# A change to a kernel

A Trainium2 kernel in Tile for eight cores. Each change is traced through the code before it is run; then its result is given, and at the end why.

## The inputs

From the reference program:

~~~python
D_MODEL = 1024
BATCH = 1
SEQ = 128
DEPTH = 1
DEC_BATCH = 1
DEC_SEQ = 2048
PAST_LEN = 128
GRID_W = 64
N_HEADS = 4
HEAD_DIM = 64
V_DIM = 2 * HEAD_DIM
QK_WIDTH = N_HEADS * 2 * HEAD_DIM
ATTN_WIDTH = N_HEADS * V_DIM
CONV_WIDTH = D_MODEL - ATTN_WIDTH
CONV_K = 3
IN_WIDTH = 2 * QK_WIDTH + ATTN_WIDTH + 3 * CONV_WIDTH
D_FF = -(-8 * D_MODEL // (3 * 256)) * 256
ROPE_THETA = 10000.0
Q_BLOCK = 128
EPS = 1e-6
ATTN_SCALE = HEAD_DIM ** -0.5
kernel_name = "hybrid_diffattn_shortconv_dit_step"
_drawn_inputs = setup_float32
def setup_float32(seed: int = 0) -> dict:
    key = jax.random.key(0)
    ks = jax.random.split(key, 24)
    f32 = jnp.float32
    nrm = lambda k, s, sc: jax.random.normal(k, s, f32) * sc
    gain = lambda k, s: 1.0 + 0.1 * jax.random.normal(k, s, f32)
    return {
        "x_prompt": nrm(ks[0], (BATCH, SEQ, D_MODEL), 1.0),
        "x_sample": nrm(ks[1], (DEC_BATCH, DEC_SEQ, D_MODEL), 1.0),
        "cache_k": nrm(ks[2], (DEC_BATCH, DEPTH, PAST_LEN, N_HEADS, 2 * HEAD_DIM), 1.0),
        "cache_v": nrm(ks[3], (DEC_BATCH, DEPTH, PAST_LEN, N_HEADS, V_DIM), 1.0),
        "c": nrm(ks[4], (DEC_BATCH, D_MODEL), 1.0),
        "c_ctx": nrm(ks[5], (D_MODEL,), 1.0),
        "w_ada": nrm(ks[6], (DEPTH, D_MODEL, 6 * D_MODEL), 0.5 * D_MODEL ** -0.5),
        "b_ada": nrm(ks[7], (DEPTH, 6 * D_MODEL), 0.02),
        "g_attn_pre": gain(ks[8], (DEPTH, D_MODEL)),
        "g_attn_post": gain(ks[9], (DEPTH, D_MODEL)),
        "g_ffn_pre": gain(ks[10], (DEPTH, D_MODEL)),
        "g_ffn_post": gain(ks[11], (DEPTH, D_MODEL)),
        "w_in": nrm(ks[12], (DEPTH, D_MODEL, IN_WIDTH), D_MODEL ** -0.5),
        "conv_w": nrm(ks[13], (DEPTH, CONV_K, CONV_WIDTH), CONV_K ** -0.5),
        "conv_b": nrm(ks[14], (DEPTH, CONV_WIDTH), 0.02),
        "lambda_q1": nrm(ks[15], (DEPTH, HEAD_DIM), 0.1),
        "lambda_k1": nrm(ks[16], (DEPTH, HEAD_DIM), 0.1),
        "lambda_q2": nrm(ks[17], (DEPTH, HEAD_DIM), 0.1),
        "lambda_k2": nrm(ks[18], (DEPTH, HEAD_DIM), 0.1),
        "g_subln": gain(ks[19], (DEPTH, V_DIM)),
        "w_out": nrm(ks[20], (DEPTH, D_MODEL, D_MODEL), D_MODEL ** -0.5),
        "w_ffn_in": nrm(ks[21], (DEPTH, D_MODEL, 2 * D_FF), D_MODEL ** -0.5),
        "w_ffn_out": nrm(ks[22], (DEPTH, D_FF, D_MODEL), D_FF ** -0.5),
    }
def setup_float32(seed=0):
    import zlib
    import numpy as np
    out = dict(_drawn_inputs(seed))
    spreads = {}
    factors = {'cache_k': 8.0,
     'cache_v': 8.0,
     'conv_b': 27.271,
     'lambda_q1': 7.626,
     'lambda_k1': 8.0,
     'lambda_q2': 8.0,
     'lambda_k2': 200.0,
     'g_subln': 3.471}
    for name, (base, spread) in spreads.items():
        noise = np.random.default_rng([zlib.crc32(name.encode()), seed]).standard_normal(out[name].shape)
        drawn = base * np.exp(spread * noise) if base else spread * noise
        out[name] = __import__('jax').numpy.asarray(drawn.astype(out[name].dtype))
    for name, factor in factors.items():
        out[name] = (out[name] * factor).astype(out[name].dtype)
    return out
def setup_inputs():
    return {k: jnp.asarray(v).astype(jnp.bfloat16) for k, v in setup_float32(0).items()}
~~~

## The kernel

This version passes the check below. Parts that the changes do not touch are left out, as marked.

~~~python
import math
from contextlib import ExitStack
import numpy as np
import ml_dtypes
import concourse.bass as bass
import concourse.tile as tile
from concourse import mybir
AF = mybir.ActivationFunctionType
OP = mybir.AluOpType
AX = mybir.AxisListType
BF = mybir.dt.bfloat16
F32 = mybir.dt.float32
EPS = 1e-6
GROUPS = [list(range(8))]
D = 1024
NH = 4
NQ = 276
L_MIN, L_MAX = 1e-20, 1e30
LAMBDA_INIT = 0.8 - 0.6 * math.exp(0.0)
def input_shard_spec():
    ax = ("core_a", "core_b", "hbm")
    return {
        "w_ada": (None, ax, None),
        "c": (None, ax),
        "c_ctx": (ax,),
    }
# ... lines 27 to 47 left out
def _consts():
    c = np.zeros((128, 384), np.float32)
    c[:, 0:128] = np.eye(128)
    for i in range(128):
        if i % 32 < 16:
            c[i + 16, 128 + i] = -1.0
        else:
            c[i - 16, 128 + i] = 1.0
    c[:, 256:384] = 1.0
    return c.astype(ml_dtypes.bfloat16)
def _consts32():
    c = np.zeros((128, 4), np.float32)
    for p in range(16):
        c[p, p % 2] = 1.0
    for p in range(128):
        c[p, 2] = 1.0 if (p // 16) % 2 == 0 else 0.0
        c[p, 3] = 0.0 if (p // 16) % 2 == 0 else -1.0
    return c
def kernel(tc, ins, outs):
    nc = tc.nc
    consts = (nc.inline_tensor(_tables(), "rot_tab"), nc.inline_tensor(_consts(), "cst_bf"), nc.inline_tensor(_consts32(), "cst_f32"))
    with tc.sbuf_pool(name="keep", bufs=1) as keep:
        flag = keep.tile([1, 1], mybir.dt.int32, name="flag")
        _layer(tc, ins, outs, consts, flag, False)
        bad = nc.values_load(flag[:], min_val=0, max_val=1)
        with tc.If(bad != 0, preferred_fallthrough_block=False):
            _layer(tc, ins, outs, consts, None, True)
def _layer(tc, ins, outs, consts, flag, safe):
    nc = tc.nc
    V, S, T, P = nc.vector, nc.scalar, nc.tensor, nc.gpsimd
    SP = P if safe else nc.sync
    ET = mybir.EngineType
    xs_d = ins["x_sample"][0]
    xp_d = ins["x_prompt"][0]
    w_in = ins["w_in"][0].rearrange("(k p) n -> p k n", p=128)
    w_out = ins["w_out"][0].rearrange("(k p) n -> p k n", p=128)
    w_f1 = ins["w_ffn_in"][0].rearrange("(k p) n -> p k n", p=128)
    w_f2 = ins["w_ffn_out"][0].rearrange("(k p) n -> p k n", p=128)
    tab_d, cst_d, c32_d = consts
    with ExitStack() as es:
        big = es.enter_context(tc.sbuf_pool(name="big", bufs=1))
        sm = es.enter_context(tc.sbuf_pool(name="sm", bufs=1))
        wk = es.enter_context(tc.sbuf_pool(name="wk", bufs=2))
        ps = es.enter_context(tc.psum_pool(name="ps", bufs=1))
        ms1 = ExitStack()
        ms1.enter_context(tc.manual_schedule())
        def bt(shape, dt, off, name):
            return big.tile(shape, dt, offset=off, name=name)
        def after(a, b):
            tc.add_manual_dep(a.ins, b.ins.name, mybir.DependencyInfo(mybir.DependencyClass.Sync, mybir.DependencyReason.DATA), reason="gate")
        def order(a, b):
            tc.add_manual_dep(a.ins, b.ins.name, mybir.DependencyInfo(mybir.DependencyClass.NoSync, mybir.DependencyReason.DATA), reason="order")
        def ps_s():
            return ps.tile([128, 2, 512], F32, name="S", tag="S", bufs=2)
        def ps_m():
            return ps.tile([128, 512], F32, name="mm", tag="mm", bufs=2)
        def bf8(pt):
            return pt[:].bitcast(BF).rearrange("p (k t) -> p k t", k=8)
        A0, B0, C0, D0, E0, F0 = 0, 24576, 49152, 83200, 128256, 173312
        class Region:
            def __init__(self, lo, hi):
                self.p, self.hi = lo, hi
            def tile(self, shape, dt, name):
                n = 4 if dt == F32 else 2
                for d in shape[1:]:
                    n *= d
                t = big.tile(shape, dt, offset=self.p, name=name)
                self.p += (n + 31) // 32 * 32
                assert self.p <= self.hi, (name, self.p, self.hi)
                return t
        RE = Region(E0 + 32768, E0 + 45056)
        RD = Region(D0 + 39232, E0)
        RA = Region(A0 + 16384, B0)
        RX = Region(A0 + 16384, B0)
# ... lines 122 to 127 left out
        V_all = bt([128, 8, 2, 4, 130], BF, C0 + 17408, "V_all")
        wada = bt([128, 6144], BF, D0, "wada")
        xs = bt([128, 2, 1024], BF, D0 + 12288, "xs")
        xh = bt([20, 1024], BF, D0 + 12288 + 4096, "xh")
# ... lines 132 to 136 left out
        t1s = [RF1.tile([128, 256], BF, f"t1_{i}") for i in range(2)]
        t2s = [RF1.tile([128, 256], BF, f"t2_{i}") for i in range(2)]
        kbs = [RF1.tile([128, 274], BF, f"kb_{i}") for i in range(2)]
        junkt = [RD.tile([128, 1024], BF, f"junk{i}") for i in range(2)]
        kmine = RE.tile([128, 4, 272], BF, "kmine")
        vmine = RE.tile([128, 2, 4, 130], BF, "vmine")
        vpm = RE.tile([16, 512], BF, "vpm")
        VP = RE.tile([128, 512], BF, "VP")
        par = RE.tile([128, 128], BF, "par")
        kcr = RE.tile([128, 4, 128], BF, "kcr")
        lamr = RE.tile([1, 4, 64], BF, "lamr")
        cst = sm.tile([128, 384], BF, name="cst")
        ident, perm, ones = cst[:, 0:128], cst[:, 128:256], cst[:, 256:384]
        c32 = sm.tile([128, 4], F32, name="c32")
        sel = sm.tile([16, 2], BF, name="sel")
        fmine = sm.tile([2, 64], BF, name="fmine")
        fall = sm.tile([16, 64], BF, name="fall")
        tab = bt([128, 514], BF, F0 + 7488, "tab")
        msk = sm.tile([128, 2], BF, name="msk")
        cond = sm.tile([128, 2], BF, name="cond")
        vc = sm.tile([128, 4, 130], BF, name="vc")
        uT = sm.tile([128, 8, NQ], BF, name="uT")
        xT = sm.tile([128, 8, 4, 68], BF, name="xT")
        catT = sm.tile([128, 8, 4, 68], BF, name="catT")
        qz = sm.tile([128, 4, 2, 2, 128], BF, name="qz")
        qpz = RE.tile([128, 4, 128], BF, "qpz")
        epsb = sm.tile([128, 1], F32, name="epsb")
        V.memset(epsb[:], EPS)
        warm = bt([128, 256], BF, F0 + 6400, "warm")
        V.memset(warm[:], 0.0)
        SP.dma_start(cond[:, 0:1], ins["c"][0].unsqueeze(1))
        SP.dma_start(cond[:, 1:2], ins["c_ctx"][:].unsqueeze(1))
        XQ = P if safe else S
        pid_x = XQ.partition_id()
        for a in range(2):
            SP.dma_start(wada[:, 1024 * a:1024 * a + 1024], ins["w_ada"][0, :, 1024 * a:1024 * a + 1024])
            XQ.dma_start(xs[:, a, :], xs_d[bass.ds(pid_x * 256 + 128 * a, 128), :])
        S.preload_act_table_set("natural_log_exp_and_others")
        pid_s = SP.partition_id()
        SP.dma_start(xh[2:18, :], xp_d[bass.ds(pid_s * 16, 16), :])
        SP.dma_start(xh[0:1, :], xs_d[bass.ds((pid_s * 256 + 2047) % 2048, 1), :])
        SP.dma_start(xh[1:2, :], xs_d[bass.ds((pid_s * 256 + 256) % 2048, 1), :])
        SP.dma_start(xh[18:19, :], xp_d[bass.ds((pid_s * 16 + 127) % 128, 1), :])
        SP.dma_start(xh[19:20, :], xp_d[bass.ds((pid_s * 16 + 16) % 128, 1), :])
        SP.dma_start(wkvq[:, :, 512:768], w_in[:, :, 512:768])
        P.dma_start(cst[:], cst_d[:])
        prow = {}
        rows = 0
        plist = []
        for nm, n in (("b_ada", 48), ("g_attn_pre", 8), ("g_attn_post", 8), ("g_ffn_pre", 8), ("g_ffn_post", 8),
                      ("conv_w", 12), ("conv_b", 4), ("g_subln", 1)):
            prow[nm] = rows
            src = ins[nm][0]
            if nm == "conv_w":
                src = src.rearrange("a (r f) -> (a r) f", f=128)
            elif nm == "g_subln":
                src = src.unsqueeze(0)
            else:
                src = src.rearrange("(r f) -> r f", f=128)
            plist.append((rows, n, src))
            rows += n
        nrow = rows
        for r0, n, src in plist[0:2]:
            P.dma_start(par[r0:r0 + n, :], src)
        P.dma_start(c32[:], c32_d[:])
        parB = RE.tile([64, 128], BF, "parB")
        e1 = sm.tile([128, 2], F32, name="e1")
        S.activation(e1[:], cond[:], AF.Exp, scale=-1.0)
        V.tensor_scalar(e1[:], e1[:], 1.0, None, OP.add)
        V.reciprocal(e1[:], e1[:])
        sil = sm.tile([128, 2], BF, name="sil")
        o_sil = V.tensor_tensor(sil[:], e1[:], cond[:], OP.mult)
        def rstd_cols(out, ss, n, scale):
            t = wk.tile(list(out.shape), F32, name="lnt", tag="lnt", bufs=2)
            S.activation(t[:], ss, AF.Ln, bias=epsb[0:n, :], scale=scale)
            return S.activation(out, t[:], AF.Exp, scale=-0.5)
        ces = ExitStack()
        cc = ces.enter_context(tc.collective(replica_groups=GROUPS, sems=6, shared_outs=[G1[:], G2[:], K_all[:], V_all[:], VP[:], fall[:]]))
        def heat(n):
            pw = ps.tile([128, 2, 129], F32, name="acc", tag="acc", bufs=2)[:].rearrange("p a b -> p (a b)")
            for _ in range(n):
                T.matmul(pw[:, 0:256], lhsT=warm[:, 0:128], rhs=warm[:], start=True, stop=True)
        ss = sm.tile([128, 3], F32, name="ss")
        rst = sm.tile([128, 3], F32, name="rst")
# ... lines 221 to 226 left out
        def xn_stat(i, eng):
            n = 128 if i < 2 else 20
            if eng is S:
                q_ = S.activation(junkt[1][0:n, :], xsrc[i], AF.Square, accum_out=ss[0:n, i:i + 1])
            else:
                q_ = V.scalar_tensor_tensor(jk0[0:n, :], xsrc[i], 1.0, xsrc[i], OP.mult, OP.mult, accum_out=ss[0:n, i:i + 1])
            return q_
        def xn_rstd(i):
            n = 128 if i < 2 else 20
            rstd_cols(rst[0:n, i:i + 1], ss[0:n, i:i + 1], n, 1.0 / D)
        def xn_fin(i):
            n = 128 if i < 2 else 20
            V.tensor_scalar(xns[i][0:n, :], xsrc[i], rst[0:n, i:i + 1], None, OP.mult)
        V.memset(vmine[:, :, :, 128:130], 1.0)
        heat(10)
        xn_stat(0, V)
        gp1 = []
        for a in range(2):
            pt = ps_s()
            for b in range(2):
                c0 = 1024 * a + 512 * b
                T.matmul(pt[0:2, b, :], lhsT=sil[:], rhs=wada[:, c0:c0 + 512], start=True, stop=True)
                gp1.append(S.copy(part1[:, c0:c0 + 512], pt[0:2, b, :]))
        i1 = cc.remote_dma_broadcast_einops(G1[:], part1[:], remote_sem=cc.sems[0], repeat="R p f -> S (R p) f")
        xn_stat(1, V)
        xn_rstd(0)
        xn_fin(0)
        ph = ps_m()
        phb = bf8(ph)
        for k in range(8):
            T.transpose(phb[:, k, 0:20], xh[:, 128 * k:128 * k + 128], ident[0:20, 0:20])
        S.activation(sqh[:], phb[:, :, 0:20], AF.Square)
        heat(3)
        for r0, n, src in plist[2:]:
            P.dma_start(parB[r0 - 56:r0 - 56 + n, :], src)
        def gated(dst, src, g):
            d = SP.dma_start(dst, src)
            if g is not None:
                after(d, g)
            return d
        gated(wkvq[:, :, 768:1024], w_in[:, :, 768:1024], gp1[-1])
        SP.dma_start(tab[:], tab_d[bass.ds(pid_s, 1)].squeeze(0))
        SP.dma_start(wkvq[:, :, 1024:1536], w_in[:, :, 1024:1536])
        SP.dma_start(wkvq[:, :, 0:512], w_in[:, :, 0:512])
        SP.dma_start(wada[:, 2048:6144], ins["w_ada"][0, :, 2048:6144])
        def xn_tr(i):
            n = 128
            pt = ps_m()
            pb = bf8(pt)
            for k in range(8):
                T.transpose(pb[:, k, 0:n], xns[i][0:n, 128 * k:128 * k + 128], ident[0:n, 0:n])
            return lambda: V.tensor_copy(xnT[:, :, 128 * i:128 * i + n], pb[:, :, 0:n])
        xn_rstd(1)
        xn_fin(1)
        V.tensor_copy(xhT[:], phb[:, :, 0:20])
        V.tensor_copy(xT[:, :, :, 64:68], phb[:, :, 2:18].rearrange("p k (q t) -> p k q t", q=4))
        V.tensor_copy(sel[:], c32[0:16, 0:2])
        xn_tr(0)()
        pn_ = ps.tile([128, 2, 129], F32, name="acc", tag="acc", bufs=2)
        for k in range(8):
            T.matmul(pn_[:, 0, 0:20], lhsT=ones, rhs=sqh[:, k, :], start=(k == 0), stop=(k == 7))
        rstd_cols(rh[:], pn_[:, 0, 0:20], 128, 1.0 / D)
        ev1 = xn_tr(1)
        V.tensor_tensor(xnT[:, :, 256:276], xhT[:], rh[:].unsqueeze(1).to_broadcast([128, 8, 20]), OP.mult)
        parT = sm.tile([128, 112], F32, name="parT")
        ev1()
        pp = ps_m()
        T.transpose(pp[:, 0:28].bitcast(BF), par[0:56, :], ident[0:56, 0:56])
        V.tensor_copy(parT[:, 0:56], pp[:, 0:28].bitcast(BF))
        def pcol(nm, i=0, n=1):
            return parT[:, prow[nm] + i:prow[nm] + i + n]
        def gather_mod(G, n, b0, name):
            md = sm.tile([128, n, 2], F32, name=name)
            pt = ps_m()
            for i in range(n):
                T.matmul(pt[:, 2 * i:2 * i + 2], lhsT=G[:, 128 * i:128 * i + 128], rhs=sel[:], start=True, stop=True)
            V.tensor_tensor(md[:], pt[:, 0:2 * n].rearrange("p (n c) -> p n c", c=2),
                            parT[:, b0:b0 + n].unsqueeze(2).to_broadcast([128, n, 2]), OP.add)
            return md
        cc.wait_inc(cc.sems[0], i1, acquire=[G1[:]])
        md1 = gather_mod(G1, 16, 0, "md1")
        heat(3)
        Aat = sm.tile([128, 8, 2], F32, name="Aat")
        gb = parT[:, prow["g_attn_pre"]:prow["g_attn_pre"] + 8].unsqueeze(2).to_broadcast([128, 8, 2])
        V.scalar_tensor_tensor(Aat[:], md1[:, 8:16, :], 1.0, gb, OP.add, OP.mult)
        up = bt([128, 8, 18], F32, F0 + 6912, "up")
# ... lines 313 to 320 left out
        def proj(out, w, col, ncol):
            for k in range(8):
                T.matmul(out, lhsT=w[:, k, col:col + 128], rhs=uT[:, k, 0:ncol], start=(k == 0), stop=(k == 7))
        def proj4(col, fin, hook=None):
            def rot(h):
                kb = kbs[h % 2]
                t1, t2 = t1s[h % 2], t2s[h % 2]
                pr = ps_m()
                T.matmul(pr[:, 0:256], lhsT=perm, rhs=kb[:, 0:256], start=True, stop=True)
                V.tensor_tensor(t1[:], kb[:, 0:256], tab[:, 0:256], OP.mult)
                V.tensor_tensor(t2[:], pr[:, 0:256], tab[:, 256:512], OP.mult)
                return fin(h, t1, t2, kb)
            for h in range(4):
                pk = ps_s()
                proj(pk[:, 0, 0:274], wkvq, col + 128 * h, 274)
                S.copy(kbs[h % 2][:], pk[:, 0, 0:274])
# ... lines 337 to 342 left out
        def fin_k(h, t1, t2, kb):
            S.copy(kmine[:, h, 256:272], kb[:, 258:274])
            return V.tensor_tensor(kmine[:, h, 0:256], t1[:], t2[:], OP.add)
        last_k = proj4(512, fin_k)
        for i in range(3):
            n = 128 if i < 2 else 16
            pv = ps_m()
            c0 = 128 * i if i < 2 else 258
            for k in range(8):
# ... lines 352 to 358 left out
            else:
                V.tensor_copy(vpm[:], pv[0:16, :])
        for i, nm in enumerate(("lambda_q1", "lambda_k1", "lambda_q2", "lambda_k2")):
            P.dma_start(lamr[0:1, i, :], ins[nm][:])
        P.dma_start(kcr[:], ins["cache_k"][0, 0])
        P.memset(vc[:, :, 128:130], 1.0)
        P.dma_start(vc[:, :, 0:128], ins["cache_v"][0, 0])
        P.memset(qpz[:], 0.0)
        P.memset(qz[:], 0.0)
# ... lines 368 to 371 left out
        def fin_q(h, t1, t2, qb):
            for m in range(2):
                sl = slice(64 * m, 64 * m + 64)
                fq.append(V.tensor_tensor(qz[sl, h, :, m, :], t1[sl, :].rearrange("p (j q) -> p j q", j=2), t2[sl, :].rearrange("p (j q) -> p j q", j=2), OP.add))
                c = (h * 2 + m) * 16
                P.tensor_copy(qpz[sl, h, c:c + 16], qb[sl, 258:274])
        def raw_x(h):
            if h == 3:
                return
            i = h - 1
            pb = bf8(ps_m())
            for k in range(8):
                T.transpose(pb[:, k, :], xsrc[i][:, 128 * k:128 * k + 128], ident)
            V.tensor_copy(xT[:, :, 2 * i:2 * i + 2, 0:64], pb[:, :, 0:128].rearrange("p k (q t) -> p k q t", q=2))
        last_q = proj4(0, fin_q, raw_x)
        for fh in range(2):
            for s_ in range(3):
                c0 = 512 * s_ + 256 * fh
                gated(wcv[:, :, c0:c0 + 256], w_in[:, :, 1536 + c0:1536 + c0 + 256], fq[0] if (fh, s_) == (0, 0) else None)
        wo = bt([128, 8, 1024], BF, A0, "wo")
        SP.dma_start(wo[:], w_out)
        def part2_mm(a):
            def go():
                for b in range(2):
                    c0 = 1024 * a + 512 * b
                    pt = ps_m()
                    T.matmul(pt[0:2, :], lhsT=sil[:], rhs=wada[:, 2048 + c0:2048 + c0 + 512], start=True, stop=True)
                    V.tensor_copy(part2[:, c0:c0 + 512], pt[0:2, :])
                if a == 3:
                    st["i5"] = cc.remote_dma_broadcast_einops(G2[:], part2[:], remote_sem=cc.sems[4], repeat="R p f -> S (R p) f")
            return go
        last_q()
        pp = ps_m()
        T.transpose(pp[:, 0:32].bitcast(BF)[:, 0:nrow - 56], parB[0:nrow - 56, :], ident[0:nrow - 56, 0:nrow - 56])
        V.tensor_copy(parT[:, 56:nrow], pp[:, 0:32].bitcast(BF)[:, 0:nrow - 56])
        gsub = sm.tile([128, 1], F32, name="gsub")
        V.tensor_scalar(gsub[:], pcol("g_subln"), 1.0 - LAMBDA_INIT, None, OP.mult)
        kcT = bt([128, 4, 128], BF, A0 + 22528, "kcT")
        pb = bf8(ps_m())
        for h in range(4):
            T.transpose(pb[:, h, :], kcr[:, h, :], ident)
        V.tensor_copy(kcT[:], pb[:, 0:4, :])
        lp = RE.tile([1, 2, 64], F32, "lp")
        lv = lamr[:].rearrange("o (a b) d -> o a b d", b=2)
        V.tensor_tensor(lp[:], lv[:, :, 0, :], lv[:, :, 1, :], OP.mult)
        l2 = sm.tile([1, 2], F32, name="l2")
        V.tensor_reduce(l2[:], lp[:], AX.X, OP.add)
        S.activation(l2[:], l2[:], AF.Exp)
        l1 = sm.tile([1, 1], F32, name="l1")
        V.tensor_tensor(l1[:], l2[:, 1:2], l2[:, 0:1], OP.subtract)
        V.tensor_scalar(l1[:], l1[:], -LAMBDA_INIT, None, OP.add)
        one1 = RE.tile([1, 128], F32, "one1")
        V.memset(one1[:], 1.0)
        nlam = sm.tile([128, 1], F32, name="nlam")
        pco = sm.tile([128, 1], F32, name="pco")
        ms1.close()
        es.enter_context(tc.manual_schedule(engines={ET.PE, ET.SP, ET.Pool}))
        def side_lam():
            pl = ps_m()
            T.matmul(pl[:, 0:1], lhsT=one1[:], rhs=l1[:], start=True, stop=True)
            V.tensor_copy(nlam[:], pl[:, 0:1])
            V.tensor_tensor(pco[:], nlam[:], c32[:, 3:4], OP.mult)
            V.tensor_scalar(pco[:], pco[:], -1.0, None, OP.mult)
            V.tensor_tensor(pco[:], pco[:], c32[:, 2:3], OP.add)
        cts = [[RF2.tile([128, NQ], BF, f"ct{i}_{s}") for s in range(4)] + [RF2.tile([128, 274], F32, f"yc{i}")] for i in range(2)]
        def conv_mm(f, s):
            def go():
                pk = ps_m()
                proj(pk[:, 0:NQ], wcv, 512 * s + 128 * f, NQ)
                V.tensor_copy(cts[f % 2][s][:], pk[:, 0:NQ])
                if s == 2:
                    conv_el(f)
            return go
        def conv_el(f):
            bg, cg, xi, z, y = cts[f % 2]
            zh = wk.tile([128, 4], BF, name="zh", tag="zh")
# ... lines 448 to 454 left out
            P.tensor_tensor(z[:, 259:275], cg[:, 258:274], xi[:, 258:274], OP.mult)
            V.tensor_scalar(y[:], z[:, 1:275], pcol("conv_w", 4 + f), pcol("conv_b", f), OP.mult, OP.add)
            V.scalar_tensor_tensor(y[:], z[:, 0:274], pcol("conv_w", f), y[:], OP.mult, OP.add)
            V.scalar_tensor_tensor(y[:], z[:, 2:276], pcol("conv_w", 8 + f), y[:], OP.mult, OP.add)
            V.tensor_tensor(catT[:, 4 + f, :, 0:64], bg[:, 0:256].rearrange("p (j t) -> p j t", j=4), y[:, 0:256].rearrange("p (j t) -> p j t", j=4), OP.mult)
            P.tensor_tensor(catT[:, 4 + f, :, 64:68], bg[:, 258:274].rearrange("p (j t) -> p j t", j=4), y[:, 258:274].rearrange("p (j t) -> p j t", j=4), OP.mult)
# ... lines 461 to 465 left out
        skt = RE.tile([128, 4, 128], BF, "skt")
        KP = kcr
        pp_ = RF4.tile([128, 128], F32, "pp_")
        pa = RF4.tile([128, 128], BF, "pa")
        paT = RF4.tile([128, 128], BF, "paT")
        osq = RF4.tile([128, 64], BF, "osq")
        rp = RF4.tile([128, 64], F32, "rp")
        ot = RF4.tile([128, 64], F32, "ot")
        def side_kp():
            for h in range(4):
                P.tensor_copy(KP[:, h, :].rearrange("p (r t) -> p r t", r=8), K_all[:, :, h, 256:272])
        def side_state():
            pb = bf8(ps_m())
            for h in range(4):
                T.transpose(pb[:, h, :], KP[:, h, :], ident)
            V.tensor_copy(skt[:], pb[:, 0:4, :])
            P.dma_start(outs[2][0, 0], skt[:])
            P.dma_start(outs[3][0, 0].rearrange("t h e -> t (h e)"), VP[:])
        def side_ps():
            pS = ps_m()
            for h in range(4):
                T.matmul(pS[:, 0:128], lhsT=qpz[:, h, :], rhs=KP[:, h, :], start=(h == 0), stop=(h == 3))
            mx = sm.tile([128, 1], F32, name="mx")
            V.tensor_reduce(mx[:], pS[:, 0:128], AX.X, OP.max)
            V.tensor_scalar(mx[:], mx[:], -0.125, None, OP.mult)
            lpr = sm.tile([128, 1], F32, name="lpr")
            S.activation(pp_[:], pS[:, 0:128], AF.Exp, bias=mx[:], scale=0.125, accum_out=lpr[:])
            V.reciprocal(lpr[:], lpr[:])
            V.tensor_tensor(lpr[:], lpr[:], pco[:], OP.mult)
            V.tensor_scalar(pa[:], pp_[:], lpr[:], None, OP.mult)
        def side_pt():
            pt = ps_m()
            T.transpose(pt[:, 0:64].bitcast(BF), pa[:], ident)
            V.tensor_copy(paT[:], pt[:, 0:64].bitcast(BF))
        def side_po():
            po = ps_m()
            for h in range(4):
                for m in range(2):
                    T.matmul(po[:, 16 * h:16 * h + 16], lhsT=VP[:, 128 * h:128 * h + 128], rhs=paT[:, (2 * h + m) * 16:(2 * h + m) * 16 + 16],
                             start=(m == 0), stop=(m == 1))
            S.activation(osq[:], po[:, 0:64], AF.Square)
            V.tensor_copy(ot[:], po[:, 0:64])
        def side_pn():
            pm = ps_m()
            T.matmul(pm[:, 0:64], lhsT=ones, rhs=osq[:], start=True, stop=True)
            rstd_cols(rp[:], pm[:, 0:64], 128, 1.0 / 128)
            V.tensor_tensor(ot[:], ot[:], rp[:], OP.mult)
            V.tensor_scalar(catT[:, 0:4, :, 64:68], ot[:].rearrange("p (h j t) -> p h j t", h=4, j=4), gsub[:], None, OP.mult)
        def bcp(nm):
            return parT[:, prow[nm]:prow[nm] + 8].unsqueeze(2).to_broadcast([128, 8, 2])
        def side_m2b():
            cc.wait_inc(cc.sems[4], st["i5"], acquire=[G2[:]])
            md2 = gather_mod(G2, 32, 16, "md2")
            GA, AFm, GF = [sm.tile([128, 8, 2], F32, name=nm) for nm in ("GA", "AFm", "GF")]
            V.tensor_tensor(GA[:], md2[:, 0:8, :], bcp("g_attn_post"), OP.mult)
            V.scalar_tensor_tensor(AFm[:], md2[:, 16:24, :], 1.0, bcp("g_ffn_pre"), OP.add, OP.mult)
            V.tensor_tensor(GF[:], md2[:, 24:32, :], bcp("g_ffn_post"), OP.mult)
            for nm, src in (("GA", GA[:]), ("AFm", AFm[:]), ("BFm", md2[:, 8:16, :]), ("GF", GF[:])):
                t = sm.tile([128, 8, 68], BF, name=nm + "x")
                P.tensor_copy(t[:, :, 0:64], src[:, :, 0:1].to_broadcast([128, 8, 64]))
                P.tensor_copy(t[:, :, 64:68], src[:, :, 1:2].to_broadcast([128, 8, 4]))
                st[nm] = t
        side_kp()
        x1 = xT
        u2 = uT[:].rearrange("p k t -> p (k t)")[:, 0:2176].rearrange("p (k q t) -> p k q t", k=8, q=4)
        mixs = [bt([128, 8, 136], BF, F0 + 4352 + 2176 * j, f"mix{j}") for j in range(2)]
        sqs = [bt([128, 8, 136], BF, F0 + 2176 * j, f"sq{j}") for j in range(2)]
        def sumsq(sq, w):
            pn = ps_m()
            for f in range(8):
                T.matmul(pn[:, 0:w], lhsT=ones, rhs=sq[:, f, 0:w], start=(f == 0), stop=(f == 7))
            r = wk.tile([128, 136], BF, name="r", tag="r")
            st["rs"] = rstd_cols(r[:, 0:w], pn[:, 0:w], 128, 1.0 / D)
            return r
        def product_pieces(j, w, mm_k):
            mix, sq = mixs[j], sqs[j]
            def piece(fs):
                def go():
                    pm_ = ps_m()
                    n = len(fs)
                    for a, f in enumerate(fs):
                        mm_k(pm_[:, w * a:w * a + w], f)
                    src = pm_[:, 0:n * w].rearrange("p (a t) -> p a t", a=n)
                    S.activation(sq[:, fs[0]:fs[0] + n, 0:w], src, AF.Square)
                    V.tensor_copy(mix[:, fs[0]:fs[0] + n, 0:w], src)
                return go
            return [piece(fs) for fs in (((0, 1, 2), (3, 4, 5), (6, 7)) if w > 128 else ((0, 1, 2, 3), (4, 5, 6, 7)))]
        def wide(t, f0, nf, nq):
            return t[:, f0:f0 + nf, :].unsqueeze(2).to_broadcast([128, nf, nq, 68])
        def resid(q0, nq, mix, r, gate, xo, sqn=None):
            w = 68 * nq
            for f0 in (0, 4):
# ... lines 558 to 560 left out
                V.tensor_tensor(m4, m4, wide(gate, f0, 4, nq), OP.mult)
                if xo is None:
                    ya = sqs[0][:, f0:f0 + 4, :]
                    for o, sl in ((ya[:, :, 0:128], slice(0, 64)), (ya[:, :, 128:136], slice(64, 68))):
# ... lines 565 to 567 left out
                V.tensor_tensor(o, m4, x1[:, f0:f0 + 4, q0:q0 + nq, :], OP.add)
                if sqn is not None:
                    S.activation(sqn[:, f0:f0 + 4, 0:w], o.rearrange("p k q t -> p k (q t)"), AF.Square)
        def make_u2(j):
            q0 = 2 * j
            r = sumsq(sqs[j], 136)
            for f0 in (0, 4):
                un = mixs[j][:, f0:f0 + 4, :]
                u4 = un.rearrange("p k (q t) -> p k q t", q=2)
                V.tensor_tensor(un, x1[:, f0:f0 + 4, q0:q0 + 2, :].rearrange("p k q t -> p k (q t)"), r[:].unsqueeze(1).to_broadcast([128, 4, 136]), OP.mult)
                V.tensor_tensor(u4, u4, wide(st["AFm"], f0, 4, 2), OP.mult)
                V.tensor_tensor(u2[:, f0:f0 + 4, q0:q0 + 2, :], u4, wide(st["BFm"], f0, 4, 2), OP.add)
        def mo(j):
            def f_(out, f):
                for k in range(8):
                    T.matmul(out, lhsT=wo[:, k, 128 * f:128 * f + 128], rhs=catT[:, k, 2 * j:2 * j + 2, :].rearrange("p q t -> p (q t)"),
                             start=(k == 0), stop=(k == 7))
            return f_
        def norm_a(j):
            def go():
                r = sumsq(sqs[j], 136)
                resid(2 * j, 2, mixs[j], r, st["GA"], x1, sqs[j])
            return go
        def ktile(h, kt):
            if kt == 16:
                return kcT[:, h, :]
            r, a = kt // 2, kt % 2
            return K_all[:, r, h, 128 * a:128 * a + 128]
        def vtile(h, kt):
            if kt == 16:
                return vc[:, h, 0:129]
            r, a = kt // 2, kt % 2
            return V_all[:, r, a, h, 0:129]
        pTs = [RA.tile([128, 4, 2, 128], BF, f"pT{i}") for i in range(3)]
        lall = sm.tile([128, 2, 4, 2], F32, name="lall")
        on_ = bt([128, 128], F32, A0 + 23552, "on_")
        jk_ = bt([128, 128], BF, A0 + 24064, "jk_")
        def finish_head(j, h, acc):
            rl = wk.tile([128, 2], F32, name="rl", tag="rl")
            V.tensor_copy(lall[:, j, h, :], acc[:, :, 128])
            V.reciprocal(rl[:], lall[:, j, h, :])
            V.tensor_scalar(rl[:, 1:2], rl[:, 1:2], nlam[:], None, OP.mult)
            on = on_
            os_ = wk.tile([128, 1], F32, name="os_", tag="os_")
            V.tensor_scalar(on[:], acc[:, 1, 0:128], rl[:, 1:2], None, OP.mult)
            V.scalar_tensor_tensor(on[:], acc[:, 0, 0:128], rl[:, 0:1], on[:], OP.mult, OP.add)
            jk = jk_
            V.scalar_tensor_tensor(jk[:], on[:], 1.0, on[:], OP.mult, OP.mult, accum_out=os_[:])
            ro = wk.tile([128, 1], F32, name="ro", tag="ro")
            ob = wk.tile([128, 128], BF, name="ob", tag="ob")
            def mid():
                rstd_cols(ro[:], os_[:], 128, 1.0 / 128)
                V.tensor_scalar(ob[:], on[:], ro[:], None, OP.mult)
            def tail():
                pb = bf8(ps_m())
                T.transpose(pb[:, 0, :], ob[:], ident)
                V.tensor_scalar(catT[:, h, 2 * j:2 * j + 2, 0:64], pb[:, 0, :].rearrange("p (q t) -> p q t", q=2), gsub[:], None, OP.mult)
            return mid, tail
        KT = [[0, 1, 2, 3], [4, 5, 6, 7], [8, 9, 10], [11, 12, 13], [14, 15, 16]]
        chunks = [(j, h, c) for j in range(2) for h in range(4) for c in range(5)]
        fill = [(i, part2_mm(i)) for i in range(4)]
        fill += [(4, side_state), (5, side_lam), (6, side_ps), (8, side_pt), (9, side_po), (11, side_pn)]
        fill += [(11 + i, conv_mm(i // 3, i % 3)) for i in range(12)]
        fill.append((23, side_m2b))
        fill += [(27 + i, g) for i, g in enumerate(product_pieces(0, 136, mo(0)))] + [(31, norm_a(0)), (35, lambda: make_u2(0))]
        accs = {}
        pend = []
        tails = {}
        def pv(j, h, c, pT):
            if c == 0:
                accs[j, h] = ps.tile([128, 2, 129], F32, name="acc", tag="acc", bufs=2)
            acc = accs[j, h]
            for b, kt in enumerate(KT[c]):
                for m in range(2):
                    T.matmul(acc[:, m, :], lhsT=pT[:, b, m, :], rhs=vtile(h, kt), start=(kt == 0 and m == 0), stop=(kt == 16), skip_group_check=True)
            if c == 4:
                tails[j, h] = finish_head(j, h, acc)
        def attend():
            for ci, (j, h, c) in enumerate(chunks):
                n = len(KT[c])
                pc = ps_s()
                pf = pc[:].rearrange("p a b -> p (a b)").rearrange("p (k m q) -> p k m q", k=4, m=2)
                for b, kt in enumerate(KT[c]):
                    T.matmul(pf[:, b], lhsT=ktile(h, kt), rhs=qz[:, h, j], start=True, stop=True)
                pT = pTs[ci % 3]
# ... lines 653 to 655 left out
                if c == 1 and ci >= 10:
                    tails[divmod(ci // 5 - 2, 4)][1]()
                if fill and ci >= fill[0][0]:
                    fill.pop(0)[1]()
                pend.append((j, h, c, pT))
                if len(pend) > 2:
                    pv(*pend.pop(0))
            while pend:
                pv(*pend.pop(0))
        def attend_safe():
            for j in range(2):
                for h in range(4):
                    diag = row_max(j, h)
                    acc = ps_m()[:, 0:258].rearrange("p (m e) -> p m e", m=2)
                    for c in range(5):
                        pc = ps_s()
                        pf = pc[:].rearrange("p a b -> p (a b)").rearrange("p (k m q) -> p k m q", k=4, m=2)
                        n = len(KT[c])
                        for b, kt in enumerate(KT[c]):
                            T.matmul(pf[:, b], lhsT=ktile(h, kt), rhs=qz[:, h, j], start=True, stop=False)
                            T.matmul(pf[:, b], lhsT=ones, rhs=diag, start=False, stop=True)
                        pT = pTs[c % 3]
                        S.activation(pT[:, 0:n], pf[:, 0:n], AF.Exp, scale=0.125)
                        for b, kt in enumerate(KT[c]):
                            for m in range(2):
                                T.matmul(acc[:, m, :], lhsT=pT[:, b, m, :], rhs=vtile(h, kt), start=(kt == 0 and m == 0), stop=(kt == 16), skip_group_check=True)
                    for t in finish_head(j, h, acc):
                        t()
        def row_max(j, h):
            dg = mixs[1][:].rearrange("p k t -> p (k t)")[:, 0:256]
            mx = wk.tile([128, 10], F32, name="mxr", tag="mxr", bufs=1)
            for m in range(2):
                lq = qz[:, h, j, m, :]
                for r0 in range(0, 10, 4):
                    pc = ps_s()
                    nr = min(4, 8 - r0)
                    for i in range(0, nr, 2):
                        for b in range(2):
                            T.matmul(pc[:, i // 2, 256 * b:256 * b + 256], lhsT=lq, rhs=K_all[:, r0 + i + b, h, 0:256], start=True, stop=True)
                    if nr > 0:
                        V.tensor_reduce(mx[:, 5 * m + r0 // 4:5 * m + r0 // 4 + 1], pc[:].rearrange("p a b -> p (a b)"), AX.X, OP.max)
                    else:
                        T.matmul(pc[:, 0, 0:128], lhsT=lq, rhs=kcT[:, h, :], start=True, stop=True)
                        V.tensor_reduce(mx[:, 5 * m + 2:5 * m + 3], pc[:, 0, 0:128], AX.X, OP.max)
                V.tensor_reduce(mx[:, 5 * m + 4:5 * m + 5], mx[:, 5 * m:5 * m + 3], AX.X, OP.max)
                V.tensor_scalar(dg[:, 128 * m:128 * m + 128], ident, mx[:, 5 * m + 4:5 * m + 5], -1.0, OP.mult, OP.mult)
            return dg
        if safe:
            for _, g in fill[:23]:
                g()
            attend_safe()
            for _, g in fill[23:]:
                g()
            fill = []
        else:
            attend()
        assert not fill
        w_o1 = product_pieces(1, 136, mo(1))
        w1a = bt([128, 8, 2, 11, 128], BF, D0, "w1a")
        w1b = bt([128, 8, 2, 11, 128], BF, E0, "w1b")
        w2a = bt([128, 12, 1024], BF, B0, "w2a")
        w2b = bt([128, 10, 1024], BF, C0, "w2b")
        hT = [bt([128, 22, 136], BF, C0 + 20480 + 5984 * j, f"hT{j}") for j in range(2)]
        for g, wt in enumerate((w1a, w1b)):
            for k in range(0, 8, 4):
                for s in range(2):
                    SP.dma_start(wt[:, k:k + 4, s].rearrange("p k i f -> p k (i f)"),
                                 w_f1[:, k:k + 4, 2816 * s + 1408 * g:2816 * s + 1408 * g + 1408])
        SP.dma_start(w2a[:], w_f2[:, 0:12, :])
        SP.dma_start(w2b[:], w_f2[:, 12:22, :])
        sil_state = {}
        NEXP = 3
        def ffn_tile(j, ip):
            pg = ps_s()
            for b in range(2):
                i = 2 * ip + b
# ... lines 732 to 737 left out
            sg = wk.tile([128, 2, 136], BF, name="sg", tag="sg")
            if j == 0 or ip < NEXP:
                e = wk.tile([128, 2, 136], F32, name="se", tag="lnt", bufs=2)
                S.copy(sg[:], gate)
                V.tensor_tensor(sg[:], up_, sg[:], OP.mult)
                S.activation(e[:], gate, AF.Exp, scale=-1.0)
                V.tensor_scalar(e[:], e[:], 1e18, None, OP.min)
                S.activation(e[:], e[:], AF.Ln, bias=1.0)
                S.activation(e[:], e[:], AF.Exp, scale=-1.0)
# ... lines 747 to 764 left out
        if not safe:
            ok = sm.tile([128, 16], BF, name="ok")
            lf = lall[:].rearrange("p j h m -> p (j h m)")
            V.tensor_scalar(ok[:], lf, L_MIN, None, OP.is_ge)
            V.scalar_tensor_tensor(ok[:], lf, L_MAX, ok[:], OP.is_le, OP.mult)
        ffn_tile(0, 2)
        norm_a(1)()
        if not safe:
            pk_ = ps_m()
            T.matmul(pk_[0:2, 0:16], lhsT=ones[:, 0:2], rhs=ok[:], start=True, stop=True)
            cnt = sm.tile([2, 1], F32, name="cnt")
            V.tensor_reduce(cnt[:], pk_[0:2, 0:16], AX.X, OP.add)
            V.tensor_scalar(fmine[:], cnt[:].to_broadcast([2, 64]), 2047.5, None, OP.is_lt)
            i6 = cc.remote_dma_broadcast_einops(fall[:], fmine[:], remote_sem=cc.sems[5], repeat="R p f -> S (R p) f")
            cc.wait_inc(cc.sems[5], i6, acquire=[fall[:]])
# ... lines 780 to 785 left out
        if not safe:
            pk_ = ps_m()
            T.matmul(pk_[0:1, 0:1], lhsT=fall[:, 0:1], rhs=ones[0:16, 0:1], start=True, stop=True)
            V.tensor_scalar(flag[:], pk_[0:1, 0:1], 0.5, None, OP.is_gt)
        for i in range(8, 11):
            ffn_tile(0, i)
        yT = u2
        GF = st["GF"]
        def m2(j, c0, w):
            def f_(out, f):
                for k in range(22):
                    wt, kk = (w2a, k) if k < 12 else (w2b, k - 12)
                    T.matmul(out, lhsT=wt[:, kk, 128 * f:128 * f + 128], rhs=hT[j][:, k, c0:c0 + w], start=(k == 0), stop=(k == 21))
            return f_
        def out_norm():
            resid(0, 2, mixs[0], sumsq(sqs[0], 136), GF, None)
        def token_major(src, n, dst):
            pt = ps_m()
            pb = bf8(pt)
            for k in range(8):
                T.transpose(pb[0:n, k, :], src(k), ident)
            V.tensor_copy(dst[:, 0:512], pt[0:n, 0:256].bitcast(BF))
            S.copy(dst[:, 512:1024], pt[0:n, 256:512].bitcast(BF))
        def gather(cg, i, dst, src):
            a = cg.remote_dma_broadcast_einops(dst, src, remote_sem=cg.sems[i], repeat="R p f -> S p R f")
            cg.wait_inc(cg.sems[i], a, acquire=[dst])
# ... lines 812 to 829 left out
        gather(cgA, 0, gatA[:], ysA)
        SP.dma_start(os_d[0:128], gatA[:])
        cga.close()
        ffn_tile(1, 5)
        token_major(lambda k: sqs[0][:, k, 128:136], 8, ysP)
        for i in range(6, 11):
            ffn_tile(1, i)
        tb2 = S.preload_act_table_set("natural_log_exp_and_others")
        order(tb2, sil_state["last"])
        gatP = bt([8, 8, 1024], BF, D0, "gatP")
        gats = [bt([n, 8, 1024], BF, D0 + 16384 * (i + 1), f"gat{i}") for i, n in enumerate((100, 36))]
        cgB = es.enter_context(tc.collective(replica_groups=GROUPS, sems=3, shared_outs=[gatP[:]] + [g[:] for g in gats]))
        gather(cgB, 2, gatP[:], ysP)
        SP.dma_start(op_d[0:8], gatP[:])
        yf = yT[:, :, 2:4, :].rearrange("p k q t -> p k (q t)")
        xf = x1[:, :, 2:4, :].rearrange("p k q t -> p k (q t)")
        cols = ((0, 100), (100, 36))
        def piece_norm(i):
            c0, w = cols[i]
            parts = [(f0, a, b) for f0 in (0, 4) for a, b in (((0, 68), (68, 100)) if i == 0 else ((0, 36),))]
            ms = [(mixs[i][:, f0:f0 + 4, a:b], f0, a, b, (c0 + a) % 68) for f0, a, b in parts]
            for m, f0, a, b, g in ms:
                V.tensor_tensor(m, m, GF[:, f0:f0 + 4, g:g + b - a], OP.mult)
            r_ = sumsq(sqs[i], w)
            order(st["rs"], tb2)
            for f0 in (0, 4):
                m = mixs[i][:, f0:f0 + 4, 0:w]
                V.tensor_tensor(m, m, r_[:, 0:w].unsqueeze(1).to_broadcast([128, 4, w]), OP.mult)
                V.tensor_tensor(yf[:, f0:f0 + 4, c0:c0 + w], m, xf[:, f0:f0 + 4, c0:c0 + w], OP.add)
        def piece_send(i):
            c0, w = cols[i]
            token_major(lambda k: yf[:, k, c0:c0 + w], w, ysb[i])
            gather(cgB, i, gats[i][:], ysb[i])
            if i == 0:
                SP.dma_start(os_d[128:192], gats[0][0:64])
                SP.dma_start(op_d[8:12], gats[0][64:68])
                SP.dma_start(os_d[192:224], gats[0][68:100])
            else:
                SP.dma_start(os_d[224:256], gats[1][0:32])
                SP.dma_start(op_d[12:16], gats[1][32:36])
# ... lines 870 to 879 left out
~~~

## The check

Each version is built for the chip and then run in the instruction-level simulator with its race detector on. The run must end, and the outputs must be finite and agree with the reference within bounds. A version can fail by a data race, a semaphore race, a deadlock, NaN or inf, wrong values, a read of memory that it has not written, or a refusal by the build. The simulator fills memory that was never written with NaN and refuses most reads of bytes that still belong to an earlier tile. Tile gives a tile its slot at its first write; tiles of one tag take their slots in the order in which the code first writes them, while other ready work may be reordered; a deadlock over slots is found when the kernel is built.

## Change 1, to the kernel above

~~~diff
--- before.py
+++ after.py
@@ -166,14 +166,15 @@
         V.memset(warm[:], 0.0)
         SP.dma_start(cond[:, 0:1], ins["c"][0].unsqueeze(1))
         SP.dma_start(cond[:, 1:2], ins["c_ctx"][:].unsqueeze(1))
+        S.preload_act_table_set("natural_log_exp_and_others")
         XQ = P if safe else S
         pid_x = XQ.partition_id()
+        SP.dma_start(wada[:, 0:1024], ins["w_ada"][0, :, 0:1024])
         for a in range(2):
-            SP.dma_start(wada[:, 1024 * a:1024 * a + 1024], ins["w_ada"][0, :, 1024 * a:1024 * a + 1024])
             XQ.dma_start(xs[:, a, :], xs_d[bass.ds(pid_x * 256 + 128 * a, 128), :])
-        S.preload_act_table_set("natural_log_exp_and_others")
         pid_s = SP.partition_id()
         SP.dma_start(xh[2:18, :], xp_d[bass.ds(pid_s * 16, 16), :])
+        SP.dma_start(wada[:, 1024:2048], ins["w_ada"][0, :, 1024:2048])
         SP.dma_start(xh[0:1, :], xs_d[bass.ds((pid_s * 256 + 2047) % 2048, 1), :])
         SP.dma_start(xh[1:2, :], xs_d[bass.ds((pid_s * 256 + 256) % 2048, 1), :])
         SP.dma_start(xh[18:19, :], xp_d[bass.ds((pid_s * 16 + 127) % 128, 1), :])
@@ -251,8 +252,7 @@
         xn_stat(1, V)
         xn_rstd(0)
         xn_fin(0)
-        ph = ps_m()
-        phb = bf8(ph)
+        phb = ps_s()[:, 0, :].bitcast(BF).rearrange("p (k t) -> p k t", k=8)
         for k in range(8):
             T.transpose(phb[:, k, 0:20], xh[:, 128 * k:128 * k + 128], ident[0:20, 0:20])
         S.activation(sqh[:], phb[:, :, 0:20], AF.Square)
@@ -281,6 +281,10 @@
         V.tensor_copy(xhT[:], phb[:, :, 0:20])
         V.tensor_copy(xT[:, :, :, 64:68], phb[:, :, 2:18].rearrange("p k (q t) -> p k q t", q=4))
         V.tensor_copy(sel[:], c32[0:16, 0:2])
+        parT = sm.tile([128, 112], F32, name="parT")
+        pp = ps.tile([128, 2, 129], F32, name="acc", tag="acc", bufs=2)[:].rearrange("p a b -> p (a b)")
+        T.transpose(pp[:, 0:28].bitcast(BF), par[0:56, :], ident[0:56, 0:56])
+        V.tensor_copy(parT[:, 0:56], pp[:, 0:28].bitcast(BF))
         xn_tr(0)()
         pn_ = ps.tile([128, 2, 129], F32, name="acc", tag="acc", bufs=2)
         for k in range(8):
@@ -288,11 +292,7 @@
         rstd_cols(rh[:], pn_[:, 0, 0:20], 128, 1.0 / D)
         ev1 = xn_tr(1)
         V.tensor_tensor(xnT[:, :, 256:276], xhT[:], rh[:].unsqueeze(1).to_broadcast([128, 8, 20]), OP.mult)
-        parT = sm.tile([128, 112], F32, name="parT")
         ev1()
-        pp = ps_m()
-        T.transpose(pp[:, 0:28].bitcast(BF), par[0:56, :], ident[0:56, 0:56])
-        V.tensor_copy(parT[:, 0:56], pp[:, 0:28].bitcast(BF))
         def pcol(nm, i=0, n=1):
             return parT[:, prow[nm] + i:prow[nm] + i + n]
         def gather_mod(G, n, b0, name):
@@ -400,17 +400,19 @@
                 if a == 3:
                     st["i5"] = cc.remote_dma_broadcast_einops(G2[:], part2[:], remote_sem=cc.sems[4], repeat="R p f -> S (R p) f")
             return go
-        last_q()
-        pp = ps_m()
-        T.transpose(pp[:, 0:32].bitcast(BF)[:, 0:nrow - 56], parB[0:nrow - 56, :], ident[0:nrow - 56, 0:nrow - 56])
-        V.tensor_copy(parT[:, 56:nrow], pp[:, 0:32].bitcast(BF)[:, 0:nrow - 56])
         gsub = sm.tile([128, 1], F32, name="gsub")
-        V.tensor_scalar(gsub[:], pcol("g_subln"), 1.0 - LAMBDA_INIT, None, OP.mult)
+        def side_par():
+            pp = ps_m()
+            T.transpose(pp[:, 0:32].bitcast(BF)[:, 0:nrow - 56], parB[0:nrow - 56, :], ident[0:nrow - 56, 0:nrow - 56])
+            V.tensor_copy(parT[:, 56:nrow], pp[:, 0:32].bitcast(BF)[:, 0:nrow - 56])
+            V.tensor_scalar(gsub[:], pcol("g_subln"), 1.0 - LAMBDA_INIT, None, OP.mult)
         kcT = bt([128, 4, 128], BF, A0 + 22528, "kcT")
-        pb = bf8(ps_m())
-        for h in range(4):
-            T.transpose(pb[:, h, :], kcr[:, h, :], ident)
-        V.tensor_copy(kcT[:], pb[:, 0:4, :])
+        def side_kc():
+            pb = bf8(ps_m())
+            for h in range(4):
+                T.transpose(pb[:, h, :], kcr[:, h, :], ident)
+            V.tensor_copy(kcT[:], pb[:, 0:4, :])
+            side_kp()
         lp = RE.tile([1, 2, 64], F32, "lp")
         lv = lamr[:].rearrange("o (a b) d -> o a b d", b=2)
         V.tensor_tensor(lp[:], lv[:, :, 0, :], lv[:, :, 1, :], OP.mult)
@@ -525,7 +527,6 @@
                 P.tensor_copy(t[:, :, 0:64], src[:, :, 0:1].to_broadcast([128, 8, 64]))
                 P.tensor_copy(t[:, :, 64:68], src[:, :, 1:2].to_broadcast([128, 8, 4]))
                 st[nm] = t
-        side_kp()
         x1 = xT
         u2 = uT[:].rearrange("p k t -> p (k t)")[:, 0:2176].rearrange("p (k q t) -> p k q t", k=8, q=4)
         mixs = [bt([128, 8, 136], BF, F0 + 4352 + 2176 * j, f"mix{j}") for j in range(2)]
@@ -625,10 +626,10 @@
             return mid, tail
         KT = [[0, 1, 2, 3], [4, 5, 6, 7], [8, 9, 10], [11, 12, 13], [14, 15, 16]]
         chunks = [(j, h, c) for j in range(2) for h in range(4) for c in range(5)]
-        fill = [(i, part2_mm(i)) for i in range(4)]
-        fill += [(4, side_state), (5, side_lam), (6, side_ps), (8, side_pt), (9, side_po), (11, side_pn)]
-        fill += [(11 + i, conv_mm(i // 3, i % 3)) for i in range(12)]
-        fill.append((23, side_m2b))
+        cm = [conv_mm(i // 3, i % 3) for i in range(12)]
+        fill = [last_q, side_lam, side_kc, side_par] + [part2_mm(i) for i in range(4)] + [side_state, side_ps, cm[0], side_pt, side_po, cm[1], side_pn] + cm[2:]
+        fill = list(enumerate(fill))
+        fill.append((25, side_m2b))
         fill += [(27 + i, g) for i, g in enumerate(product_pieces(0, 136, mo(0)))] + [(31, norm_a(0)), (35, lambda: make_u2(0))]
         accs = {}
         pend = []
@@ -701,10 +702,10 @@
                 V.tensor_scalar(dg[:, 128 * m:128 * m + 128], ident, mx[:, 5 * m + 4:5 * m + 5], -1.0, OP.mult, OP.mult)
             return dg
         if safe:
-            for _, g in fill[:23]:
+            for _, g in fill[:26]:
                 g()
             attend_safe()
-            for _, g in fill[23:]:
+            for _, g in fill[26:]:
                 g()
             fill = []
         else:
~~~

### Trace

1. Hunks in the diff's order.
 - Prologue: the table preload moves ahead of the `xs` DMAs. The `wada[:, 0:1024]` DMA stays early, and `wada[:, 1024:2048]` goes after `xh[2:18]`.
 - `phb` moves from tag mm to half 0 of a tag S tile.
 - The first `parT` transpose moves ahead of `xn_tr(0)`, and its PSUM tile moves from mm to acc.
 - `last_q()` leaves the prologue, and `side_par` and `side_kc` become closures. `side_kc` also calls `side_kp`, whose old call is removed.
 - `fill` is rebuilt with enumerated indices, and `side_m2b` goes to 25.
 - The safe split goes from 23 to 26.

2. Prologue DMAs. Columns 0:1024 and 1024:2048 of `wada` are still each written once, with the same sources. `part1` for a=1 reads 1024:2048, now behind one more DMA on SP. Tile orders that matmul on the DMA's completion, not on its queue position. `pid_s` is set before its first use. In the safe layer XQ is Pool and the preload stays on S, with no shared operand. This hunk only affects timing.

3. `phb` in tag S. Shape: `ps_s()[:, 0, :]` is 512 fp32, which bitcasts to 1024 bf16, or 8 x 128: one 2 KiB bank. Slots: the two `part1` tiles are S #1 and #2, and `phb` is #3, which needs #1 released.
 - Tile #1's last readers are the two `S.copy(part1...)` for a=0, which were issued earlier and wait on nothing later.
 - Does a later S tile wait on `phb` while its readers wait on that tile? The readers are the Square into `sqh` and the V copies to `xhT` and `xT`. Those copies precede the gather and the projections on V, and they need no PSUM tile of tag S. No cycle appears; lines 313 to 320 are left out, but they come after all these readers.
 - Transposes write bf16 pairs. Each k block starts at 128 elements and the count 20 is even, so the Trainium skill's pairing rule for 2-byte transposes puts every element at its own address.

4. `parT` in tag acc. Allocations in order are heat(10), heat(3), `pp`, `pn_`, then the later heat(3). With two slots, `pp` takes the slot of heat(10), a tile with writers only. `pn_` takes that of heat(3). The next heat needs `pp` or `pn_` released, `pp` being free after the `V.tensor_copy(parT[:, 0:56], ...)`.
 - Is there a cycle in the manual order? PE runs the `pp` transpose, the `xn_tr(0)` transposes, the `pn_` matmuls and `xn_tr(1)`. V runs the `phb` copies, `sel`, the `parT` copy, the eviction of `xn_tr(0)`, then the product with `rh`. Every PE item that a V item needs is issued before it.
 - Inputs: `plist[0:2]` covers rows 0:48 and 48:56 of `par`, loaded by Pool beforehand. `ident` is also loaded, and `parT` is allocated before its write. The reads `b0=0, n=16` and `g_attn_pre` at 48:56 follow the copy.
 - `pp` has 258 columns, so `0:28` is in range and holds 56 bf16. PSUM keeps 4+2+2 banks.

5. The fill count. 4 heads of the list, 4 `part2_mm`, 7 in the middle (`side_state` to `side_pn`) and 10 of `cm[2:]` make 25, indices 0 to 24. `side_m2b` is element 25. Then come 27, 28, 29, 31 and 35. `fill[:26]` therefore ends with `side_m2b`, as `fill[:23]` did with 4+6+12+1. In `attend` 40 chunks pop at most one each, the last at 35, so `assert not fill` holds.

6. Late `last_q`. Who reads `qz[:, 3]` or the last `qpz` copy before it? Chunks with h=3 start at ci=15 and `side_ps` is popped at 9, while `last_q` is popped at ci=0. The safe layer runs it first, before `row_max`. proj4's return is partly left out. The call form `last_q()` and `rot` show deferred rotation work on `kbs`, `t1s`, `t2s` and `tab`.
 - Is anything of those overwritten first? `tab` spans F0+7488 to F0+8516 and overlaps `mix1` (F0+6528 to F0+8704). `mix1` is first written after attention, or in the safe `row_max`, both after `last_q`. `cts` is first written at index 10 and the RF4 tiles at index 9. The chunk 0 exponential writes `pTs` at A0+16384, and `tab` is not there. The bounds of RF1 are left out, but `pTs` is in A0 whereas the RF names and `tab` belong with F0.
 - `ms1` is closed by then, so V is free to reorder, but PE and Pool stay in code order. V's reads and writes are tracked tiles. The `gated` call uses `fq[0]`, from head 0.

7. `side_kc`. `ktile` with kt=16 is first used in chunk 4, and the write is emitted at ci=2. Safe use is later still. PE reads `kcr` four times, then Pool writes the same tile as `KP`; the write-after-read is visible to Tile because KP is the `kcr` object. `side_state` (8) and `side_ps` (9) follow. `K_all` is already read by PE in chunk 0, and its acquisition is not in the moved code. Pool order is the `qpz` copies, the KP copies, then the `part2` send at index 7. The KP copies wait for PE work already issued, so the send is not locked out.

8. `side_par` and `side_lam`. `gsub` and `parT[:, 56:nrow]` are written at index 3. First readers: `conv_el` at cm[2] or later (index 15), `side_pn` (14), the first tail at ci=11, and `bcp` at 25. `parB` was filled long before and sits in RE by sequential allocation, apart from `skt` and `one1`. `nlam` and `pco` are written at index 1. `finish_head` first runs when chunk 4 is popped, at ci=6, and `side_ps` reads `pco` at 9.

9. Interleaving cm[0] and cm[1] with the prompt side work. `cts[0][0]` is now written at index 10, while `pa` (written at 9) is read by `side_pt` at 11. `cts[0][1]` is written at 13, between `side_po` and `side_pn`, which reads `osq` and `ot`. Formerly all side work preceded the first conv.
 - Do RF2 and RF4 share bytes? Their bounds are left out. RF2 needs 2 x (4 x 576 + 1120) = 6848 bytes. RF4 needs 512+256+256+128+256+256 = 1664. Together they make 8512, which fits in the 8704 bytes that `sqs` and `mixs` occupy from F0. Disjoint placement is possible, and no printed line shows an overlap. This stays the one open point.

10. Readiness of j=0 outputs. `product_pieces(0)` starts at ci=27. The conv is complete at 24, `side_pn` at 14, and `tails[0, 3]` runs at ci=26 (26//5-2=3), ahead of the fill pop. `side_m2b` at 25 precedes `norm_a` at 31. `st["i5"]` is set at index 7. `make_u2` overwrites `uT` at 35, after the last conv projection.

11. Weighing. No printed line gives a missing write, a slot cycle or an unordered access. The riskiest new access is the chunk 4 read of `kcT`, closed by `side_kc` at ci=2. The residual doubt is the unseen RF2/RF4 placement. The forecast is that the version passes.

Verdict before the run: it passes the check (chance of passing: 82 in 100).

### Result

The version passed the check.

## Why change 1 passed

A near version read memory that it had not written, or went out of bounds:

~~~text
concourse.bass_interp.WorkerFailure: Worker process crashed during simulation: 1 (exit code 1), 2 (exit code 1), 3 (exit code 1), 7 (exit code 1), 8 (exit code 1)
Worker 1 raised RuntimeError: Attempt to read data for sbuf tensor nlam_541 (id: 73) accessed memory that's uninitialized
(The other workers' errors are in this exception's `raised`, and on stderr.)
~~~

From that version to this one:

~~~diff
--- before.py
+++ after.py
@@ -413,4 +413,5 @@
                 T.transpose(pb[:, h, :], kcr[:, h, :], ident)
             V.tensor_copy(kcT[:], pb[:, 0:4, :])
+            side_kp()
         lp = RE.tile([1, 2, 64], F32, "lp")
         lv = lamr[:].rearrange("o (a b) d -> o a b d", b=2)
@@ -527,5 +528,4 @@
                 P.tensor_copy(t[:, :, 64:68], src[:, :, 1:2].to_broadcast([128, 8, 4]))
                 st[nm] = t
-        side_kp()
         x1 = xT
         u2 = uT[:].rearrange("p k t -> p (k t)")[:, 0:2176].rearrange("p (k q t) -> p k q t", k=8, q=4)
@@ -628,5 +628,5 @@
         chunks = [(j, h, c) for j in range(2) for h in range(4) for c in range(5)]
         cm = [conv_mm(i // 3, i % 3) for i in range(12)]
-        fill = [last_q, side_kc, side_par] + [part2_mm(i) for i in range(4)] + [side_state, side_lam, side_ps, cm[0], side_pt, side_po, cm[1], side_pn] + cm[2:]
+        fill = [last_q, side_lam, side_kc, side_par] + [part2_mm(i) for i in range(4)] + [side_state, side_ps, cm[0], side_pt, side_po, cm[1], side_pn] + cm[2:]
         fill = list(enumerate(fill))
         fill.append((25, side_m2b))
~~~

The place that broke in the near version is `nlam`. `finish_head` reads it in `V.tensor_scalar(rl[:, 1:2], rl[:, 1:2], nlam[:], None, OP.mult)`, and only `side_lam` writes it.

`attend` holds back chunks with `if len(pend) > 2:`, so chunk 0 is popped at ci=2 and chunk 4, the first with `c == 4`, at ci=6. Within an iteration the `fill` pop comes before `pv`, so `side_lam` must stand at index 6 or lower. The new list `[last_q, side_lam, side_kc, side_par]` puts it at 1. The kernel before the change had `(5, side_lam)`, which protected the read by one chunk.

The near version queued seven closures and `side_state` first, so `side_lam` stood at index 8. The read at ci=6 was emitted with no writer before it, and Tile had nothing to order it after. The message names `nlam_541` as uninitialized but not the reading instruction; in the printed code the only other read of `nlam` is in `side_lam` itself, after its write. The safe layer runs all of `fill[:26]` before `attend_safe`, so it does not have this risk.

The other lines that differ mend a second fault, which the message does not report. With `side_kp()` still called ahead of `attend`, Pool overwrote `kcr` (as `KP`) before the queued `side_kc` transposed it, so `kcT` would have held the prompt's keys in place of the cache's. Calling `side_kp()` at the end of `side_kc` puts the overwrite after the transposes.

The deciding rule comes from the code's emission order together with the message: for most reads, as for this one of `nlam`, the bytes of the tile that are read must be written earlier in program order than the read.

On a chip. No chip run of this version is shown, and a pass in the simulator leaves that open.

The trace in hindsight. The forecast was right. Step 8 decided it: `side_lam` at index 1, chunk 4 popped at ci=6, `pco` read at 9; all three recount correctly. Step 11 ranked the chunk 4 read of `kcT` as riskiest, while the near version stopped on `nlam`, a read that step 8 had closed. The near version's unreported second fault did lie on the way to `kcT`; step 7 had closed it by finding the transposes of `kcr` ahead of the `KP` copies. Step 9 left open whether RF2 and RF4 share bytes, since their bounds are left out; its 6848, 1664 and 8512 bytes recount, and the pass shows no harm from their placement in the simulator, not whether they share bytes. Steps 3 and 6 also touch left-out lines, step 6 by inferring the body behind `last_q()` and the place of the RF1 tiles.

To carry over. When prologue work moves into a fill list that a delayed pipeline pops one entry per chunk, count for each closure its index against the chunk at which the first reader of its tile is emitted, including the pipeline's delay (here ci=6 for `nlam`).
